# Four-layer modulated trunk with S5, mLSTM, conformer and feed-forward blocks

A Trainium2 kernel in Tile, and a series of changes to it. Each change is traced through the code, then its result is given.

The kernel runs four layers over 256 context and 256 latent tokens; each layer is a mixer (S5, mLSTM, conformer, S5) followed by a gated feed-forward block, with a scaled residual and a normalisation after each. The matrix products of the dense projections split both operands into a high and a low part and run three matmuls per term in `mm3`, accumulating in PSUM tiles. The last S5 layer is built in `s5_part`: tokens go through the DRAM tensor `ns` into `w`, are reordered into `v`, transposed and modulated into `U`, turned into per-block state increments in `ST`, and then scanned on Vector. Its context part runs as a list of steps, popped by a hook between the matmuls of the preceding `ffn`, and its latent part runs in `s5_last`. Tiles share tagged slot rings (`h`, `whl`, `w32`, `f5`), and the framework derives cross-engine waits from the traced accesses to each tile.

## The inputs

The reference program's inputs, by name, type and shape:

~~~text
x: float32 [1, 256, 1024]
c: float32 [1, 1024]
ctx: float32 [1, 256, 1024]
c_ctx: float32 [1024]
mod_w: float32 [4, 1024, 6144]
mod_b: float32 [4, 6144]
post_ln_g: float32 [4, 2, 1024]
post_ln_b: float32 [4, 2, 1024]
ffn_w_gate: float32 [4, 1024, 2816]
ffn_w_up: float32 [4, 1024, 2816]
ffn_conv_w: float32 [4, 3, 3, 2816]
ffn_conv_b: float32 [4, 2816]
ffn_w_down: float32 [4, 2816, 1024]
s5_lambda_re: float32 [2, 2, 64, 64]
s5_lambda_im: float32 [2, 2, 64, 64]
s5_log_dt: float32 [2, 2, 64]
s5_b_re: float32 [2, 2, 64, 64, 16]
s5_b_im: float32 [2, 2, 64, 64, 16]
s5_c_re: float32 [2, 2, 64, 16, 64]
s5_c_im: float32 [2, 2, 64, 16, 64]
s5_d: float32 [2, 1024]
s5_w_glu: float32 [2, 1024, 2048]
s5_b_glu: float32 [2, 2048]
ml_w_up: float32 [1, 1024, 4096]
ml_conv_w: float32 [1, 3, 2048]
ml_conv_b: float32 [1, 2048]
ml_w_q: float32 [1, 2048, 2048]
ml_w_k: float32 [1, 2048, 2048]
ml_w_v: float32 [1, 2048, 2048]
ml_w_gates: float32 [1, 3, 2048, 16]
ml_b_gates: float32 [1, 16]
ml_gn_g: float32 [1, 2048]
ml_skip: float32 [1, 2048]
ml_w_down: float32 [1, 2048, 1024]
cv_w_in: float32 [1, 1024, 2048]
cv_b_in: float32 [1, 2048]
cv_dw_w: float32 [1, 31, 1024]
cv_dw_b: float32 [1, 1024]
cv_ln_g: float32 [1, 1024]
cv_ln_b: float32 [1, 1024]
cv_w_out: float32 [1, 1024, 1024]
cv_b_out: float32 [1, 1024]
~~~

## The kernel

This version passes the check below. Parts that the changes do not touch are left out, as marked.

~~~python
import math
from collections import deque
from contextlib import ExitStack
import numpy as np
import concourse.bass as bass
import concourse.tile as tile
from concourse import mybir
F32 = mybir.dt.float32
F32R = mybir.dt.float32r
AF = mybir.ActivationFunctionType
ALU = mybir.AluOpType
P = 128
D = 1024
DEPTH = 4
KD = D // P
FH = 2816
NF = FH // P
E = 2048
KE = E // P
NH = 4
HD = 512
G = 64
GS = 16
ALPHA = (2 * DEPTH) ** 0.25
EPS = 1e-5
NEG = -1e30
TWO_PI = 2.0 * math.pi
MAGIC = 12582912.0
# ... lines 29 to 31 left out
CTX, LAT = 0, 1
NB = 64 * 64
NH16 = 6
WHL = 5
W32 = 5
NF5 = 8
NKEEP = 3
PE_TAPS = (0, -2, 2, -4, 4, -6, 6)
POOL_TAPS = (-15, 15, -14, 14, -13, 13, -12, 12)
def rd(ap):
    return ap.bitcast(F32)
def view(ap, dims, off=0):
    return bass.AP(tensor=ap.tensor, offset=ap.offset + off, ap=[list(ap.ap[0])] + [list(d) for d in dims])
class Trunk:
    def __init__(self, ctx, tc, A, out):
        self.tc, self.nc, self.A, self.out = tc, tc.nc, A, out
        ep = lambda **k: ctx.enter_context(tc.tile_pool(**k))
# ... lines 49 to 57 left out
        c = self.cp.tile([P, 560], F32, name="consts")
        nc.sync.dma_start(c, A["consts"])
        self.ident = c[:, 0:128]
        self.tri = (c[:, 128:256], c[:, 256:384])
        self.foldi, self.foldf = c[:, 384:392], c[:, 392:400]
# ... lines 63 to 68 left out
        self.lncol = self.cp.tile([P, 2 * DEPTH, 2, KD], F32, name="lncol")
        nc.sync.dma_start(self.lncol, A["lncol"])
        self.mods = {}
        cc = self.cp.tile([P, KD, 2], F32, name="ccin")
        nc.sync.dma_start(cc, A["cc"])
        self.cs = self.cp.tile([P, KD, 32], F32, name="cs")
        nc.vector.memset(self.cs, 0.0)
        nc.scalar.activation(self.cs[:, :, 0:2], cc, AF.Silu)
        self.fillers = deque()
        self.load = {"V": 0.0, "G": 0.0}
        self.lo_n = 0
        self.lo_pat = "V"
        self.last_w = None
        self.final = False
        self.pre = self.mm
        self.nf0, self.nf1, self.nf2, self.nf3 = 2, 16, 2, 2
    def fill(self, n=1):
        for _ in range(n):
            if self.fillers:
                self.fillers.popleft()()
    def drain(self):
        self.fill(len(self.fillers))
    def mm(self, name="mm"):
        return self.pm.tile([P, 512], F32, tag="mm", name=name)
    def acc(self, name="acc"):
        return self.pa.tile([P, 512], F32, tag="acc", name=name)
    def f5(self, name):
        return self.sp.tile([P, 512], F32, tag="f5", name=name, bufs=NF5)
    def slot(self, name, dt=F32):
        return self.hp.tile([P, 4096], dt, tag="h", name=name, bufs=NH16)
    def quarters(self, name, dt=F32R):
        st = {"n": 0}
        def get(_=None):
            i = st["n"] % 4
            if i == 0:
                st["t"] = self.slot(name, dt).rearrange("p (a n) -> p a n", a=4)
            st["n"] += 1
            q = st["t"][:, i]
            return q.rearrange("p (h n) -> p h n", h=2) if dt == F32R else q
        return get
    def zt(self, name):
        return self.zp.tile([P, D], F32, tag="z", name=name, bufs=4)
    def eng(self, n, rate_g=2.1, base_g=150.0, rate_v=1.04, base_v=70.0):
# ... lines 112 to 115 left out
        self.load["G"] = g
        return self.nc.gpsimd
    def lo(self, out, src, hi, e=None):
        if e is None:
            e = self.lo_pat[self.lo_n % len(self.lo_pat)]
            self.lo_n += 1
        (self.nc.vector if e == "V" else self.nc.gpsimd).tensor_tensor(out=out, in0=src, in1=rd(hi), op=ALU.subtract)
    def split(self, src, hi, lo, e=None, he="A"):
        nc = self.nc
        if he == "A":
            nc.scalar.copy(hi, src)
        elif he == "V":
            nc.vector.tensor_copy(hi, src)
        else:
            nc.gpsimd.tensor_scalar(out=hi, in0=src, scalar1=1.0, scalar2=None, op0=ALU.mult)
        self.lo(lo, src, hi, e)
    def wraw(self, src, tag="w32", bufs=W32):
        w = self.wp.tile([P, 1024], F32, tag=tag, name=tag, bufs=bufs)
        dst = w if len(src.shape) == 2 else w.rearrange("p (k n) -> p k n", k=src.shape[1])
        self.last_w = self.nc.sync.dma_start(dst, src)
        return w
    def wload(self, src):
        w = self.wraw(src)
        hl = self.wp.tile([P, 2, 1024], F32R, tag="whl", name="whl", bufs=WHL)
        self.split(w, hl[:, 0], hl[:, 1])
        return hl
    def mm3(self, ps, wh, wl, xh, xl, first, last):
        mm = self.nc.tensor.matmul
        mm(ps, wh, xh, start=first, stop=False)
        mm(ps, wh, xl, start=False, stop=False)
        mm(ps, wl, xh, start=False, stop=last)
    def dense(self, outs, X, spans):
        for a, b in spans:
            for ps, hls in outs:
                nk = len(X)
                kc = nk // len(hls)
                for k in range(nk):
                    w = hls[k // kc].rearrange("p h (k n) -> p h k n", k=kc)[:, :, k % kc]
                    x = X[k]
                    self.mm3(ps[:, a:b], w[:, 0], w[:, 1], x[:, 0, a:b], x[:, 1, a:b], k == 0, k == nk - 1)
    def natural(self, X, src, tts, emit, hook=None):
        nk = len(X)
        for half in range(2):
            accs = {t: self.acc(f"nat{t}") for t in tts}
            for k0 in range(0, nk, 2):
                hl = self.wload(src(half, k0))
                for kk in range(2):
                    x, k = X[k0 + kk], k0 + kk
                    w = hl[:, :, kk * 512:(kk + 1) * 512]
                    for t in tts:
                        ts = slice(t * P, (t + 1) * P)
                        self.mm3(accs[t], x[:, 0, ts], x[:, 1, ts], w[:, 0], w[:, 1], k == 0, k == nk - 1)
                if hook:
                    hook()
            for t in tts:
                emit(t, half, accs[t])
    def tail(self, X, src, tts, emit, end):
        nk = len(X)
        hls = [self.wload(src(k)) for k in range(nk)]
        def mms(t):
            ts = slice(t * P, (t + 1) * P)
            res = []
            for half in range(2):
                ps = self.acc(f"tl{t}")
                for k in range(nk):
                    w = hls[k][:, :, half * 512:(half + 1) * 512]
                    self.mm3(ps, X[k][:, 0, ts], X[k][:, 1, ts], w[:, 0], w[:, 1], k == 0, k == nk - 1)
                res.append(ps)
            return res
        return self.close(tts, mms, lambda t, r: [emit(t, half, r[half]) for half in range(2)], end)
    def close(self, tts, mms, emit, end, X=None):
        R, z, hdst, nxt = end
        if nxt and X is None:
            X = nxt["begin"]()
        pend, outs = None, []
        for t in tts:
            r = mms(t)
            if pend is not None:
                nxt["pair"](pend, z, X)
                pend = None
            emit(t, r)
            self.norm(z[t], z[t], D)
            outs.append(t)
            if t in (1, 3):
                if nxt:
                    pend = t // 2
            if t == 2:
                while len(outs) > 1:
                    self.post(R, z, outs.pop(0), hdst)
        if pend is not None:
            nxt["pair"](pend, z, X)
        for t in outs:
            self.post(R, z, t, hdst)
        return X
    def mod_units(self, l, order=(1, 0, 2, 4, 3, 5), ring=("w32", W32), late=False):
        nc, A = self.nc, self.A
        st = {}
        def begin():
            col = self.cp.tile([P, 6, KD, 2], F32, tag="mcol", name=f"mcol{l}", bufs=2)
            self.mods[l] = (col, self.dp.tile([4, D], F32, name=f"grow{l}"))
        def unit(v, k):
            if k == 0:
                mb = self.sp.tile([P, 256], F32, tag="mb", name="mb", bufs=1)
                nc.sync.dma_start(mb, A["modb"][l, v])
                st[v] = (mb, self.mm(f"mod{v}"))
            mb, ps = st[v]
            w = self.wraw(A["modw"][l, k * P:(k + 1) * P, v * D:(v + 1) * D], *ring)
            for q in range(4):
                nc.tensor.matmul(ps[32 * q:32 * q + 32, 0:256], self.cs[:, k, :], w[:, q * 256:(q + 1) * 256],
                                 start=(k == 0), stop=(k == KD - 1), skip_group_check=True)
        def finish(v):
            mb, ps = st.pop(v)
            col, grow = self.mods[l]
            r = self.sp.tile([P, 256], F32, tag="mrow", name=f"mrow{v}", bufs=1)
            nc.vector.scalar_tensor_tensor(out=r, in0=ps[:, 0:256], scalar=(0.0 if v in (0, 3) else 1.0),
                                           in1=mb, op0=ALU.add, op1=ALU.add)
            if v in (2, 5):
                for rr in range(2):
                    i = (0 if v == 2 else 2) + rr
                    nc.sync.dma_start(grow[i:i + 1].rearrange("o (q n) -> (o q) n", q=4), r[rr:P:32, :])
                return
            tp = self.mm(f"modt{v}")
            for hf in range(2):
                nc.tensor.transpose(tp[:, hf * P:(hf + 1) * P], r[:, hf * P:(hf + 1) * P], self.ident)
            nc.vector.tensor_copy(col[:, v].rearrange("p (q f) r -> p q f r", f=2), view(tp, [[32, 4], [128, 2], [1, 2]]))
        units = [[lambda v=v, k=k: unit(v, k) for k in range(KD)] for v in order]
        fins = [lambda v=v: finish(v) for v in order]
        if late:
            return [begin] + sum(units, []) + fins
        return [begin] + sum([u + [f] for u, f in zip(units, fins)], [])
    def ucols(self, l, sub, fold):
        nc = self.nc
        col, _ = self.mods[l]
        v = 0 if sub == 0 else 3
        if fold is None:
            return col[:, v + 1], col[:, v]
        ab = self.cp.tile([P, 2, KD, 2], F32, tag="ucol", name=f"ucol{l}{sub}", bufs=2)
        g = self.lncol[:, fold, 0, :].unsqueeze(2).to_broadcast([P, KD, 2])
        b = self.lncol[:, fold, 1, :].unsqueeze(2).to_broadcast([P, KD, 2])
        nc.vector.tensor_tensor(out=ab[:, 0], in0=col[:, v + 1], in1=g, op=ALU.mult)
        nc.vector.tensor_tensor(out=ab[:, 1], in0=col[:, v + 1], in1=b, op=ALU.mult)
        nc.vector.tensor_tensor(out=ab[:, 1], in0=ab[:, 1], in1=col[:, v], op=ALU.add)
        return ab[:, 0], ab[:, 1]
    def ut_pair(self, part, n, cols, X):
# ... lines 260 to 263 left out
        for k in range(KD):
# ... lines 265 to 267 left out
            u = self.sp.tile([P, 256], F32, tag="u2", name="u2", bufs=2)
# ... lines 269 to 277 left out
    def norm(self, dst, src, width, e="A"):
        nc = self.nc
        ns = (width + 511) // 512
        st = self.sp.tile([P, 2, 6], F32, tag="st", name="st", bufs=4)
        for i in range(ns):
            nc.vector.bn_stats(st[:, i, :], src[:, i * 512:(i + 1) * 512])
        mv = self.sp.tile([P, 4], F32, tag="mv", name="mv", bufs=4)
        nc.vector.bn_aggr(mv[:, 0:2], st[:, 0:ns, :].rearrange("p a b -> p (a b)"))
        nc.vector.tensor_scalar(out=mv[:, 1:2], in0=mv[:, 1:2], scalar1=EPS, scalar2=None, op0=ALU.add)
        nc.gpsimd.tensor_tensor(out=mv[:, 2:3], in0=mv[:, 1:2], in1=self.half, op=ALU.pow)
        nc.vector.scalar_tensor_tensor(out=mv[:, 3:4], in0=mv[:, 0:1], scalar=-1.0, in1=mv[:, 2:3],
                                       op0=ALU.mult, op1=ALU.mult)
        if e == "A":
            nc.scalar.activation(dst, src, AF.Identity, scale=mv[:, 2:3], bias=mv[:, 3:4])
        else:
            nc.vector.tensor_scalar(out=dst, in0=src, scalar1=mv[:, 2:3], scalar2=mv[:, 3:4], op0=ALU.mult, op1=ALU.add)
    def rows(self, l, sub, tts):
# ... lines 295 to 297 left out
        R = {}
# ... lines 299 to 335 left out
    def hdram(self, name):
        h = self.dp.tile([4, P, D], F32, name=name)
        return lambda t: h[t]
    def ffn(self, l, X, tts, hsrc, hdst, pool, nxt, mid=None):
        nc, A = self.nc, self.A
        lat = 0 not in tts
        spans = [(256, 512)] if lat else [(0, 512)]
        a0 = 256 if lat else 0
        hact = self.quarters("hid")
        cw = self.sp.tile([P, NF, 10], F32, tag="cw", name="cw", bufs=1)
        nc.sync.dma_start(cw, A["fconv"][l])
        z = {t: self.zt(f"z{t}") for t in tts}
        hid = {}
        def gu(fs, stag=False):
            if stag and not lat:
                outs = []
                for f in fs:
                    for j, nm in ((0, "pg"), (1, "pu")):
                        outs.append((self.mm(nm), [self.wload(A["fgu"][l, f, j])]))
                self.dense(outs, X, [(0, 256), (256, 512)])
                for i, f in enumerate(fs):
                    hid[f] = self.ffn_act(cw[:, f], outs[2 * i][0], outs[2 * i + 1][0], a0, hact)
                return
            for f in fs:
                pg, pu = self.mm("pg"), self.mm("pu")
                self.dense([(pg, [self.wload(A["fgu"][l, f, 0])])], X, spans)
                self.dense([(pu, [self.wload(A["fgu"][l, f, 1])])], X, spans)
                hid[f] = self.ffn_act(cw[:, f], pg, pu, a0, hact)
                self.fill(pool["fill"])
        def part(f0, f1, first, ts=tts, hook=None):
            def emit(t, half, ps):
                self.resid(R, z, hsrc, t, half, ps, first)
            self.natural([hid[f] for f in range(f0, f1)],
                         lambda half, k: A["fdn"][l, half, f0 + k:f0 + k + 2].rearrange("k p n -> p k n"), ts, emit, hook)
        def end(ts, hook=None):
            part(12, 18, False, ts, hook)
            if hook:
                hook(8)
            return self.tail([hid[f] for f in range(18, 22)], lambda k: A["fdn"][l, :, 18 + k].rearrange("h p n -> p h n"), ts,
                             lambda t, half, ps: self.resid(R, z, hsrc, t, half, ps, False), (R, z, hdst, nxt))
        gu((0, 1), True)
        gu(range(2, 12))
        R = self.rows(l, 1, tts)
        part(0, 12, True)
        gu(range(12, 22))
        self.drain()
        if mid is None:
            return end(tts), z
        end((0, 1))
        steps = deque(mid(z))
        def hook(n=2):
            for _ in range(min(n, len(steps))):
                steps.popleft()()
        hook(1)
        return end((2, 3), hook), z
    def ffn_act(self, w, pg, pu, a0, hact):
        nc = self.nc
        g = self.f5("gate")
        nc.scalar.copy(g[:, a0:], pg[:, a0:])
        c = self.f5("conv")
        nc.scalar.activation(c[:, a0:], pg[:, a0:], AF.Identity, scale=w[:, 4:5], bias=w[:, 9:10])
        def tap(out, src, i):
            nc.vector.scalar_tensor_tensor(out=out, in0=src, scalar=w[:, i:i + 1], in1=out, op0=ALU.mult, op1=ALU.add)
        if a0 == 0:
            tap(c[:, 1:256], g[:, 0:255], 3)
            tap(c[:, 0:255], g[:, 1:256], 5)
        cl = c[:, 256:512].rearrange("p (r w) -> p r w", r=4)
        gl = g[:, 256:512].rearrange("p (r w) -> p r w", r=4)
        for dy in (-1, 0, 1):
            for dx in (-1, 0, 1):
                if dy == 0 and dx == 0:
                    continue
                r0, r1 = max(0, -dy), 4 - max(0, dy)
                c0, c1 = max(0, -dx), 64 - max(0, dx)
                tap(cl[:, r0:r1, c0:c1], gl[:, r0 + dy:r1 + dy, c0 + dx:c1 + dx], (dy + 1) * 3 + dx + 1)
        nc.scalar.activation(g[:, a0:], c[:, a0:], AF.Gelu_apprx_tanh)
        nc.vector.tensor_tensor(out=c[:, a0:], in0=pu[:, a0:], in1=g[:, a0:], op=ALU.mult)
        x = hact()
        self.split(c[:, a0:], x[:, 0, a0:], x[:, 1, a0:], e="G")
        return x
    def conformer(self, l, X, hsrc, hdst, pool, nxt):
        nc, A = self.nc, self.A
        V = nc.vector
        hact, dact, yact = self.quarters("hx"), self.quarters("dg"), self.quarters("cvy")
        cw = self.sp.tile([P, KD, 32], F32, tag="cw", name="cvw", bufs=1)
        nc.sync.dma_start(cw, A["cvdw"])
        cb = self.sp.tile([P, KD, 4], F32, tag="cb", name="cvb", bufs=1)
# ... lines 423 to 427 left out
        def span(o):
            return max(0, -o), 256 - max(0, o)
        def conv(i, pa, pg):
# ... lines 431 to 452 left out
            def prod(dst, o):
                a, b = span(o)
                nc.scalar.activation(s2(dst)[:, :, a:b], s2(hm)[:, :, a + o:b + o], AF.Copy, scale=cw[:, i, o + 15:o + 16])
            for dst, o, e in ((c, dve_taps[0], V), (c2, dve_taps[1], V), (pacc, POOL_TAPS[0], nc.gpsimd)):
                a, b = span(o)
                gap = s2(dst)[:, :, 0:a] if a else s2(dst)[:, :, b:]
# ... lines 459 to 461 left out
            for o in POOL_TAPS[1:]:
                pr = self.f5("pr")
                a, b = span(o)
                prod(pr, o)
                nc.gpsimd.tensor_tensor(out=s2(pacc)[:, :, a:b], in0=s2(pacc)[:, :, a:b], in1=s2(pr)[:, :, a:b], op=ALU.add)
            for j, o in enumerate(dve_taps[2:]):
                a, b = span(o)
                d = c if j % 2 == 0 else c2
                V.scalar_tensor_tensor(out=s2(d)[:, :, a:b], in0=s2(hm)[:, :, a + o:b + o], scalar=cw[:, i, o + 15:o + 16],
                                       in1=s2(d)[:, :, a:b], op0=ALU.mult, op1=ALU.add)
            nc.gpsimd.tensor_tensor(out=pacc, in0=pacc, in1=c2, op=ALU.add)
            V.scalar_tensor_tensor(out=c, in0=ps, scalar=cw[:, i, 31:32], in1=c, op0=ALU.add, op1=ALU.add)
            V.tensor_tensor(out=c, in0=c, in1=pacc, op=ALU.add)
            return c
        cv = []
        for i0 in range(0, KD, 1):
            outs = [(self.mm(n), [self.wload(A["cvin"][i0, j])]) for j, n in ((0, "pa"), (1, "pg"))]
            self.dense(outs, X, [(0, 256), (256, 512)] if i0 == 0 else [(0, 512)])
            cv.append(conv(i0, outs[0][0], outs[1][0]))
            self.fill(pool["fill"])
        self.lo_pat = "V"
        z = {}
        for t in range(4):
            n = z[t] = self.zt("cvn")
            for hf in range(2):
                tp = self.mm("cvt")
                for kk in range(4):
                    nc.tensor.transpose(tp[:, kk * P:(kk + 1) * P], cv[hf * 4 + kk][:, t * P:(t + 1) * P], self.ident)
                nc.scalar.copy(n[:, hf * 512:(hf + 1) * 512], tp)
            self.norm(n, n, D, "VA"[t % 2])
        Y = []
        for k in range(KD):
            tp = self.mm("cvt2")
            for t in range(4):
                nc.tensor.transpose(tp[:, t * P:(t + 1) * P], z[t][:, k * P:(k + 1) * P], self.ident)
            u = self.f5("cvs")
            nc.scalar.activation(u, tp, AF.Silu, scale=cb[:, k, 2:3], bias=cb[:, k, 3:4])
            x = yact()
            self.split(u, x[:, 0], x[:, 1], e="V")
            Y.append(x)
        bo = self.quarters("bo", F32)()
        nc.sync.dma_start(bo, A["cv_b_out"][0:1].broadcast_to([P, D]))
        src = lambda half, k: A["cvout"][half, k:k + 2].rearrange("k p n -> p k n")
        return self.finish(l, Y, src, lambda k: A["cvout"][:, 4 + k].rearrange("h p n -> p h n"), hsrc, hdst, nxt, bo)
    def finish(self, l, Y, src, tsrc, hsrc, hdst, nxt, bias=None):
        R = self.rows(l, 0, range(4))
        z = {t: self.zt(f"z{t}") for t in range(4)}
        self.natural(Y[:-4], src, range(4), lambda t, half, ps: self.resid(R, z, hsrc, t, half, ps, True, bias))
        X = self.tail(Y[-4:], tsrc, range(4), lambda t, half, ps: self.resid(R, z, hsrc, t, half, ps, False),
                      (R, z, hdst, nxt))
        return X, z
    def mlstm(self, l, X, hsrc, hdst, pool, nxt):
        nc, A = self.nc, self.A
        V = nc.vector
# ... lines 516 to 518 left out
        mc = self.sp.tile([P, KE, 6], F32, tag="cw", name="mlcol", bufs=1)
        nc.sync.dma_start(mc, A["mlcol"])
        bg = self.sp.tile([8, 2], F32, tag="bg", name="bg", bufs=1)
        nc.sync.dma_start(bg, A["mlbg"])
        dt = lambda n, *s: self.dp.tile([*s, P, 512], F32, name=n)
        xs, bs, vs, ss = dt("xs", KE), dt("bs", KE), dt("vs", NH, 4), dt("ss", NH, 4)
        us = self.dp.tile([KD, P, 2, 512], F32, name="us")
        for k in range(KD):
            nc.sync.dma_start(us[k], rd(X[k]))
        hc = self.sp.tile([P, KE, 2], F32, tag="hc", name="hc", bufs=1)
# ... lines 529 to 556 left out
        first = [True] * 4
        def gates(which, e, rhs_list, last):
            q = e % 4
            for j, r in enumerate(rhs_list):
# ... lines 561 to 669 left out
        a8 = self.sp.tile([8, 512], F32, tag="a8", name="a8", bufs=1)
# ... lines 671 to 676 left out
        V.memset(t1, 1.0)
        def scan(out, d0, d1, init, op0, op1, bwd):
            if not bwd:
                V.tensor_tensor_scan(out=out, data0=d0, data1=d1, initial=init, op0=op0, op1=op1)
                return
            for a, b in ((0, 256), (256, 512)):
                ini = init if a == 0 else out[:, 0:1]
                rv = lambda x: view(x, [[-1, 256]], off=b - 1)
                V.tensor_tensor_scan(out=rv(out), data0=rv(d0), data1=rv(d1), initial=ini, op0=op0, op1=op1)
# ... lines 686 to 697 left out
        gm = self.cp.tile([P, 4, 2, 8], F32, name="gm")
# ... lines 699 to 704 left out
        Y = []
        yact = self.quarters("Y")
        def stage_a(hd):
# ... lines 708 to 718 left out
            VV = []
            for s in range(4):
                v = f5("vr")
                nc.sync.dma_start(v, vs[hd, s])
                if s % 2 == 0:
                    v2 = self.wp.tile([P, 2, 1024], F32R, tag="whl", name="V", bufs=WHL)
# ... lines 725 to 728 left out
        def stage_w(hd, t, ab):
# ... lines 730 to 732 left out
            den = self.sp.tile([P, 8], F32, tag="den", name="den", bufs=3)
# ... lines 734 to 764 left out
        def stage_t(t, pw, pt):
            for s in range(2 if t < 2 else 4):
                nc.tensor.transpose(pt[s][:, t * P:(t + 1) * P], pw[:, s * P:(s + 1) * P], self.ident)
        def stage_p(pt):
            PT = []
# ... lines 770 to 800 left out
        for hd in range(NH + 1):
# ... lines 802 to 814 left out
            if hd < NH:
                PT = stage_p(pt)
# ... lines 817 to 821 left out
    def s5_small(self, o, blk):
        nc, A = self.nc, self.A
        V = nc.vector
        S = [self.f5(f"s5s{i}").rearrange("p (a n) -> p a n", a=4) for i in range(3)]
# ... lines 826 to 828 left out
        crci = self.sp.tile([P, 2, 128], F32, tag="crci", name=f"crci{o}", bufs=1)
# ... lines 830 to 851 left out
        PW = [blk(f"pw{d}").rearrange("p (k r g) -> p k r g", k=8, r=2) for d in range(2)]
# ... lines 853 to 885 left out
        a8 = self.cp.tile([P, 2, 2, 2, 32], F32, tag="s5a8", name=f"s5a8_{o}", bufs=1)
# ... lines 887 to 921 left out
    def s5_params(self, S, b, qb, qc, cz):
        nc = self.nc
        V = nc.vector
# ... lines 925 to 927 left out
        X = w4(self.f5("s5x"))
# ... lines 929 to 954 left out
    def s5_g(self, S, d, b, qc, out, tmp, e, dgt):
# ... lines 956 to 958 left out
        (self.nc.gpsimd if e is self.nc.gpsimd else self.nc.sync).dma_start(dgt[b, :, d].rearrange("p (g n) -> p g n", g=8), out)
    def s5_bt(self, Bp, bt):
        nc = self.nc
        for h in range(2):
# ... lines 963 to 966 left out
    def s5_k(self, b, cz, Bp, dcol):
        nc = self.nc
        V = nc.vector
# ... lines 970 to 983 left out
    def s5_m(self, kc, Mt):
        nc = self.nc
        Mt = Mt.rearrange("p (g n) -> p g n", g=8)
        for j4 in range(2):
            tp = self.mm("mtp")
            for jj in range(4):
                w0 = (7 - (j4 * 4 + jj)) * 16
                nc.tensor.transpose(tp[:, jj * P:(jj + 1) * P], kc[:, w0:w0 + 128], self.ident)
            nc.scalar.copy(view(Mt, [[16, 4], [128, 8], [1, 16]], off=j4 * 64),
                           tp.rearrange("p (j g s) -> p j g s", j=4, g=8))
        return Mt
    def s5_scol(self, cols):
        nc = self.nc
        res = []
        for v, cv in enumerate(cols):
            sc = self.cp.tile([P, 8, KD, 2], F32, tag=f"scol{v}", name=f"scol{v}", bufs=1)
            m = self.f5("scm")[:, 0:128].rearrange("p (g n) -> p g n", g=8)
            nc.vector.tensor_tensor(out=m, in0=cv.rearrange("p k r -> p (k r)").unsqueeze(1).to_broadcast([P, 8, 2 * KD]),
                                    in1=self.gmask.unsqueeze(2).to_broadcast([P, 8, 2 * KD]), op=ALU.mult)
            ps = self.mm("scp")
            nc.tensor.matmul(ps[:, 0:P], self.rep, m.rearrange("p g n -> p (g n)"), start=True, stop=True)
            nc.vector.tensor_copy(sc.rearrange("p g k r -> p (g k r)"), ps[:, 0:P])
            res.append(sc)
        return res
    def s5_u(self, part, v, U, scol):
        nc = self.nc
        r = 1 if part == CTX else 0
        for q in range(4):
            ps = self.acc("up")
            rows = slice(32 * q, 32 * q + 32)
            for g in range(16):
                nc.tensor.transpose(ps[:, g * 32:(g + 1) * 32], v[rows, g, :], self.ident[rows, rows])
            u = U[:, q * 16:(q + 1) * 16].rearrange("p (k g) c -> p k g c", k=2)
            p4 = ps.rearrange("p (k g c) -> p k g c", k=2, g=8)
            sv = lambda x: view(x, [[2, 2], [2 * KD, 8], [0, 32]], off=q * 4 + r)
            nc.vector.tensor_tensor(out=u, in0=p4, in1=sv(scol[0]), op=ALU.mult)
            (nc.gpsimd if q % 2 else nc.vector).tensor_tensor(out=u, in0=u, in1=sv(scol[1]), op=ALU.add)
    def s5_inc(self, part, b, U, bt, ST):
        nc = self.nc
        ps = self.mm("inc")
        for gi in range(8):
            a, e, g2 = gi // 4, (gi % 4) // 2, gi % 2
            for d in range(2):
                q = 2 * d + e
                ov = view(ps[32 * q:32 * q + 32], [[128, 2], [1, 64]], off=a * 256 + g2 * 64)
                nc.tensor.matmul(ov, U[:, 8 * b + gi, :], bt[:, d, gi * P:gi * P + P], start=True, stop=True, skip_group_check=True)
        i1 = self.f5("i1")
        nc.scalar.copy(i1, ps)
        return lambda: self.s5_inct(part, b, i1, ST)
    def s5_inct(self, part, b, i1, ST):
        nc = self.nc
        p2 = self.mm("inct")
        for a in range(2):
            for ri in range(2):
                nc.tensor.transpose(view(p2, [[128, 2], [1, 64]], off=ri * 256 + a * 64),
                                    i1[:, a * 256 + ri * 128:a * 256 + ri * 128 + 128], self.ident)
        moves = [(0, 0, ST[part], 1, 31), (1, 1, ST[part], 0, 31)]
        if part == CTX:
            moves += [(0, 31, ST[LAT], 0, 1), (1, 0, ST[LAT], 31, 1)]
        for d, c0, dst, slot, n in moves:
            off = d * 2048 + slot * 64 if dst.shape[1] == 4096 else d * 64
            nc.scalar.copy(view(dst, [[32, 2], [1, 4], [64, n]], off=off + 4 * b),
                           view(p2, [[256, 2], [32, 4], [1, n]], off=d * 128 + c0))
# ... lines 1047 to 1054 left out
    def s5_scan(self, ST, a8, steps):
        V = self.nc.vector
        for k in steps:
            i, j = k % 32, (k + 1) % 32
            dp, dn = 2048 + (31 - 2 * i) * 64, 2048 + (31 - 2 * j) * 64
            prev, nxt = ST[k // 32], ST[(k + 1) // 32]
            cur = view(nxt, [[dn, 2], [32, 2], [1, 32]], off=j * 64)
            y1 = self.sp.tile([P, 2, 2, 32], F32, tag="sy1", name="sy1", bufs=2)
            y2 = self.sp.tile([P, 2, 2, 32], F32, tag="sy2", name="sy2", bufs=2)
            V.tensor_tensor(out=y1, in0=view(prev, [[dp, 2], [32, 2], [1, 32]], off=i * 64), in1=a8[:, 0], op=ALU.mult)
            V.tensor_tensor(out=y2, in0=view(prev, [[dp, 2], [-32, 2], [1, 32]], off=i * 64 + 32), in1=a8[:, 1], op=ALU.mult)
            V.tensor_tensor(out=y1, in0=y1, in1=cur, op=ALU.add)
            V.tensor_tensor(out=cur, in0=y1, in1=y2, op=ALU.add)
    def s5_st(self):
        ST = [self.slot(f"ST{i}") for i in range(2)]
# ... lines 1070 to 1072 left out
    def s5_sa(self, ST, part):
        nc = self.nc
        SA = self.slot("SA").rearrange("p (d n) -> p d n", d=2)
# ... lines 1076 to 1083 left out
    def s5_y(self, part, SA, Y0, dgt, Yx, colmajor, keep={}):
        nc = self.nc
        for ab in range(2):
            yg = self.zt("yg").rearrange("p (j a s) -> p j a s", j=8, a=8)
            for h in range(2):
                b0 = (ab * 2 + h) * 2
                gt = []
                for b in (b0, b0 + 1):
                    g = keep.get(b)
                    if g is None:
                        g = self.wp.tile([P, 2, 1024], F32, tag="whl", name="gt", bufs=WHL)
# ... lines 1095 to 1120 left out
    def glu(self, l, o, Yx):
        nc, A = self.nc, self.A
        V = nc.vector
        X = [Yx[k // 4][:, k % 4] for k in range(KD)]
        row = self.quarters("rows", F32)
        g, bias = row("g"), row("bias")
        R = dict(gl=g, gc=g, lng=row("lng"), lnb=row("lnb"))
# ... lines 1128 to 1134 left out
            def emit(t, half, gate, ps):
                hs = slice(half * 512, half * 512 + 512)
                if gate:
                    sg[t] = self.f5("sg")
                    V.tensor_tensor(out=sg[t], in0=ps, in1=bias[:, 0:512], op=ALU.add)
                    nc.scalar.activation(sg[t], sg[t], AF.Sigmoid)
                    nc.gpsimd.tensor_tensor(out=sg[t], in0=sg[t], in1=g[:, hs], op=ALU.mult)
                    return
                hr = self.f5("hr")
                nc.sync.dma_start(hr, hsrc(t)[:, hs])
                tmp = self.f5("ytmp")
                V.tensor_tensor(out=tmp, in0=ps, in1=bias[:, 512:1024], op=ALU.add)
                V.tensor_tensor(out=tmp, in0=tmp, in1=sg[t], op=ALU.mult)
                V.scalar_tensor_tensor(out=z[t][:, hs], in0=hr, scalar=ALPHA, in1=tmp, op0=ALU.mult, op1=ALU.add)
            def mms(acc, t, k, w):
                ts = slice(t * P, (t + 1) * P)
                self.mm3(acc, X[k][:, 0, ts], X[k][:, 1, ts], w[:, 0], w[:, 1], k == 0, k == KD - 1)
# ... lines 1152 to 1162 left out
                def rest(t, ks, ws):
                    for k, w in zip(ks, ws):
                        mms(accs[t], t, k, w)
# ... lines 1166 to 1179 left out
    def s5_dcol(self, o):
        dcol = self.sp.tile([P, KD], F32, tag="dcol", name="dcol", bufs=1)
        self.nc.sync.dma_start(dcol, self.A["s5d"][o])
        return dcol
    def s5_first(self, hsrc, hdst, nxt):
        nc, A, tc = self.nc, self.A, self.tc
        self.pre = self.acc
        V = nc.vector
        zt = self.zt
        dgt = self.dp.tile([8, P, 2, 1024], F32, name="dgt0")
        ST = self.s5_st()
# ... lines 1191 to 1194 left out
        S = self.s5_small(0, lambda n: pw.popleft())
# ... lines 1196 to 1199 left out
        R, Q = {}, {}
        def load(b):
            Q[b] = self.s5_load(0, b, self.f5("qb"), qcs[b % 2])
        def prep_v(b):
            self.s5_sign(*Q[b], czs[b % 2], V)
            qc, X, cz = self.s5_params(S, b, *Q[b], czs[b % 2])
            R[b] = cz, [self.s5_binc(S, d, b, X, zt("Bp"), tv, V) for d in range(2)]
        def prep_t(b):
            cz, Bp = R[b]
            bt = self.wp.tile([P, 2, 1024], F32, tag="whl", name="bt", bufs=WHL)
# ... lines 1210 to 1213 left out
        def gload(b):
            nc.gpsimd.dma_start(qcs[2 + b % 2], A["s5q"][0, b, :, 512:1024])
        def gmat(b):
# ... lines 1217 to 1222 left out
            if b >= 8 - NKEEP:
                gk = keep[b] = self.wp.tile([P, 2, 1024], F32, tag="whl", name="gt", bufs=WHL)
# ... lines 1225 to 1227 left out
        def vload(part):
            v = self.wp.tile([P, 2048], F32, tag="whl", name="v", bufs=WHL).rearrange("p (g n) -> p g n", g=16)
            nc.sync.dma_start(v, A["v0"][part])
            vs.append(v)
# ... lines 1232 to 1248 left out
        U = [U2[:, 0], U2[:, 1]]
# ... lines 1250 to 1254 left out
        for b in range(8):
            bt, kc = R.pop(b)
            tr = [self.s5_inc(part, b, U[part], bt, ST) for part in (CTX, LAT)]
            Mt = self.s5_m(kc, self.wp.tile([P, 1024], F32, tag="w32", name="Mt", bufs=W32))
# ... lines 1259 to 1272 left out
        R = part = None
        for p_ in (CTX, LAT):
# ... lines 1275 to 1277 left out
            SA = self.s5_sa(ST, p_)
# ... lines 1279 to 1294 left out
        X = nxt["begin"]()
# ... lines 1296 to 1304 left out
    def s5_prep_units(self, out):
        o = 1
        dp = lambda n, s: self.dp.tile(s, F32, name=n)
        dbt, dgt, dmt = dp("dbt", [8, P, 2, 1024]), dp("dgt", [8, P, 2, 1024]), dp("dmt", [8, P, 1024])
        st = {}
        cell = lambda p, i: p[:, i * D:i * D + D]
        def small():
            pA, pB = self.slot("pA"), self.slot("pB")
            st["c"] = [cell(p, i) for p in (pA, pB) for i in range(4)]
            pw = deque(st["c"][0:2])
            st["S"] = self.s5_small(o, lambda n: pw.popleft())
            st["dcol"] = self.s5_dcol(o)
            out.update(S=st["S"], dbt=dbt, dgt=dgt, dmt=dmt)
        V, GP = self.nc.vector, self.nc.gpsimd
        def load(b):
            qb, qc = self.s5_load(o, b, self.zt("qbc"), None)
            cz = self.f5("s5cz")
            self.s5_sign(qb, qc, cz, GP)
            st[b] = qb, qc, cz
        def params(b):
            st["p"] = self.s5_params(st["S"], b, *st.pop(b))
        def binc(b, d):
            st[f"B{d}"] = self.s5_binc(st["S"], d, b, st["p"][1], st["c"][4 + d], st["c"][2], V)
        def bt(b, d):
            self.s5_bt(st[f"B{d}"], st["c"][6])
            self.nc.scalar.dma_start(dbt[b, :, d], st["c"][6])
        def m(b):
            self.s5_m(self.s5_k(b, st["p"][2], [st["B0"], st["B1"]], st["dcol"]), st["c"][7])
            self.nc.scalar.dma_start(dmt[b], st["c"][7])
        def g(b, d):
            self.s5_g(st["S"], d, b, st["p"][0], st["c"][3], self.zt("s5t"), GP, dgt)
        def both(*fs):
            def run():
                for f in fs:
                    f()
            return run
        u = [small, lambda: load(0)]
        for b in range(8):
            P1 = lambda f, *a: (lambda: f(*a))
            u += [P1(params, b), P1(binc, b, 0), both(P1(binc, b, 1), P1(g, b, 0)),
                  both(P1(bt, b, 0), P1(g, b, 1), *([P1(load, b + 1)] if b < 7 else [])),
                  P1(bt, b, 1), P1(m, b)]
        return u
    def s5_part(self, prep, part, z):
        nc, A = self.nc, self.A
        V = nc.vector
        if part == CTX:
            prep["ns"] = self.dp.tile([512, D], F32, name="ns")
            prep["U"] = self.slot("U").rearrange("p (a g c) -> p a g c", a=2, g=G)
            cy = self.sp.tile([P, 128], F32, tag="cy", name="cy", bufs=1)
            ST = prep["ST"] = [self.slot("ST0"), cy]
            V.memset(ST[0][:, 0:64], 0.0)
            V.memset(ST[0][:, 2048 + 31 * 64:2048 + 32 * 64], 0.0)
        else:
            ST = prep["ST"]
            cy, ST[LAT] = ST[LAT], self.slot("ST1")
            V.tensor_copy(ST[LAT][:, 0:64], cy[:, 0:64])
            V.tensor_copy(ST[LAT][:, 2048 + 31 * 64:2048 + 32 * 64], cy[:, 64:128])
        ns, U = prep["ns"], prep["U"][:, part]
        ring = lambda n: self.wp.tile([P, 2048], F32, tag="whl", name=n, bufs=WHL)
        def start():
            for t in (2 * part, 2 * part + 1):
                nc.sync.dma_start(ns[t * P:(t + 1) * P], z[t])
            if part == CTX:
                w = prep["U"][:, LAT].rearrange("p g c -> p (g c)").rearrange("p (j d) -> p j d", j=8)
                src = bass.AP(tensor=ns.tensor, offset=ns.offset, ap=[[256, 4], [8 * D, 32], [D, 8], [1, 256]])
                nc.sync.dma_start(w, src)
            else:
                w = ring("w").rearrange("p (j d) -> p j d", j=8)
                for e in range(2):
                    for q in range(4):
                        src = bass.AP(tensor=ns.tensor, offset=ns.offset + (256 + e) * D + 256 * q,
                                      ap=[[2 * D, 32], [64 * D, 4], [1, 256]])
                        nc.sync.dma_start(w[32 * q:32 * q + 32, 4 * e:4 * e + 4], src)
            v = ring("v").rearrange("p (g n) -> p g n", g=16)
            V.tensor_copy(v.rearrange("p g (j s) -> p j g s", j=8), w.rearrange("p j (g s) -> p j g s", s=GS))
            self.s5_u(part, v, U, prep["scol"])
        pend = deque()
        def inc(b):
            bt = self.wp.tile([P, 2, 1024], F32, tag="whl", name="bt", bufs=WHL)
            nc.sync.dma_start(bt, prep["dbt"][b])
            pend.append(self.s5_inc(part, b, U, bt, ST))
            if b:
                pend.popleft()()
        def scan():
            pend.popleft()()
            self.s5_scan(ST, prep["S"]["a8"], range(0, 31) if part == CTX else range(31, 63))
        return [start] + [lambda b=b: inc(b) for b in range(8)] + [scan]
    def s5_last(self, prep, z, hsrc, hdst, nxt, rest=()):
        nc = self.nc
        zt = self.zt
        c8 = lambda x: x.rearrange("p (g n) -> p g n", g=8)
        for f in self.s5_part(prep, LAT, z):
            f()
        ST, U2 = prep["ST"], prep["U"]
        for u in rest:
            u()
        Y0 = self.slot("Y0")[:, 0:2048].rearrange("p (a n) -> p a n", a=16)
        for b in range(8):
            mt = c8(zt("mt"))
            nc.sync.dma_start(mt, c8(prep["dmt"][b]))
            self.s5_mu(LAT, b, U2[:, LAT], mt, Y0)
        SA = self.s5_sa(ST, LAT)
        Yx = [self.slot(f"Yx{i}", F32R).rearrange("p (q h n) -> p q h n", q=4, h=2) for i in range(2)]
        self.s5_y(LAT, SA, Y0, prep["dgt"], Yx, True)
        R, part = self.glu(3, 1, Yx)
        zs = {t: self.zt(f"z{t}") for t in (2, 3)}
        run = part((2, 3), hsrc, zs)
        for ps in range(4):
            end = run(ps)
        return self.close((2, 3), *end, (R, zs, hdst, nxt)), zs
    def next_x(self, cols):
        def begin():
            x = self.quarters("X")
            return [x() for k in range(KD)]
        return dict(begin=begin, pair=lambda part, z, X: self.ut_pair(part, z, cols(), X))
    def input_h(self):
        A = self.A
        return lambda t: A["ctx"][t * P:(t + 1) * P] if t < 2 else A["x"][(t - 2) * P:(t - 1) * P]
    def run(self):
        tc = self.tc
        lat = (2, 3)
        out = lambda t: self.out[(t - 2) * P:(t - 1) * P]
        hs = [self.input_h()] + [self.hdram(f"h{i}") for i in range(7)] + [out]
        prep = {}
        pool = dict(fill=2, vf=(2, 0, 0, 0, 0, 0, 0, 0) + (2, 2, 2, 2) * 6, z0=4, a1=4, at=2, zt=((0, 1, 0, 1), (0, 1, 0, 1), (1, 1, 1, 1), (1, 1, 1, 1), (0, 0, 0, 0)))
        pool["vfill"] = lambda: self.s5_prep_units(prep)
        pool["afill"] = lambda: self.mod_units(2)
        nx = lambda l, sub, fold: self.next_x(lambda: self.ucols(l, sub, fold))
        X, z = self.s5_first(hs[0], hs[1], nx(0, 1, 0))
        X, z = self.ffn(0, X, range(4), hs[1], hs[2], pool, nx(1, 0, 1))
        X, z = self.mlstm(1, X, hs[2], hs[3], pool, nx(1, 1, 2))
        X, z = self.ffn(1, X, range(4), hs[3], hs[4], pool, nx(2, 0, 3))
        m3 = self.mod_units(3, (1, 0, 2, 4, 3, 5))
        m3.insert(19, lambda: prep.update(scol=self.s5_scol(self.ucols(3, 0, 5))))
        self.fillers.extend(m3[:29])
        X, z = self.conformer(2, X, hs[4], hs[5], pool, nx(2, 1, 4))
        h6 = lambda t: hs[6](t) if t >= 2 else None
        _, z = self.ffn(2, X, range(4), hs[5], h6, pool, None, lambda z: self.s5_part(prep, CTX, z))
        X, z = self.s5_last(prep, z, hs[6], hs[7], nx(3, 1, 6), m3[29:])
        self.lo_pat = "VG"
        self.final = True
        self.ffn(3, X, lat, hs[7], hs[8], pool, None)
def layout(I):
    f = lambda n: np.asarray(I[n])
    c = np.ascontiguousarray
    R = {}
    R["x"], R["ctx"] = f("x")[0], f("ctx")[0]
    tok = np.stack([R["ctx"], R["x"]], 0).reshape(2, 32, 8, 4, 16, GS)
    R["v0"] = c(tok.transpose(0, 3, 1, 4, 2, 5).reshape(2, P, 16, P))
    R["cc"] = c(np.stack([f("c")[0], f("c_ctx")]).reshape(2, KD, P).transpose(2, 1, 0))
# ... lines 1456 to 1469 left out
    R["s5dt"] = c(f("s5_log_dt").reshape(2, 128))
    br, bi = (f(n).reshape(2, 2, 8, 8, 64, GS).transpose(0, 2, 4, 1, 3, 5) for n in ("s5_b_re", "s5_b_im"))
    cr, ci = (f(n).reshape(2, 2, 8, 8, GS, 64).transpose(0, 2, 5, 1, 3, 4) for n in ("s5_c_re", "s5_c_im"))
    top, bot = np.stack([br, bi, cr, ci], 3), np.stack([bi, br, ci, cr], 3)
    R["s5q"] = c(np.concatenate([top, bot], 2).reshape(2, 8, P, 1024))
# ... lines 1475 to 1513 left out
def kernel(**inputs):
# ... lines 1515 to 1518 left out
    A = {n[3:]: nc.dram_tensor(n, a.shape, mybir.dt.from_np(a.dtype), kind="ExternalInput").ap() for n, a in arrays.items()}
    out = nc.dram_tensor("out", (256, D), F32, kind="ExternalOutput").ap()
# ... lines 1521 to 1526 left out
~~~

## The check

Each version is built for the chip and then run in the instruction-level simulator with its race detector on. The run must end, and the outputs must be finite and agree with the reference within bounds. A version can fail by a data race (a PSUM bank conflict among them), a semaphore race, a deadlock, NaN or inf, wrong values, a read of memory that it has not written, or a refusal by the build. The simulator fills memory that was never written with NaN and refuses most reads of bytes that still belong to an earlier tile. Tile gives a tile its slot at its first write; tiles of one tag take their slots in the order in which the code first writes them, while other ready work may be reordered; a deadlock over slots is found when the kernel is built.

## Change 1, to the kernel above

~~~diff
--- before.py
+++ after.py
@@ -1012,7 +1012,7 @@
             ps = self.acc("up")
             rows = slice(32 * q, 32 * q + 32)
             for g in range(16):
-                nc.tensor.transpose(ps[:, g * 32:(g + 1) * 32], v[rows, g, :], self.ident[rows, rows])
+                nc.tensor.transpose(ps[:, g * 32:(g + 1) * 32], v[rows, g], self.ident[rows, rows])
             u = U[:, q * 16:(q + 1) * 16].rearrange("p (k g) c -> p k g c", k=2)
             p4 = ps.rearrange("p (k g c) -> p k g c", k=2, g=8)
             sv = lambda x: view(x, [[2, 2], [2 * KD, 8], [0, 32]], off=q * 4 + r)
@@ -1377,7 +1377,11 @@
                                       ap=[[2 * D, 32], [64 * D, 4], [1, 256]])
                         nc.sync.dma_start(w[32 * q:32 * q + 32, 4 * e:4 * e + 4], src)
             v = ring("v").rearrange("p (g n) -> p g n", g=16)
-            V.tensor_copy(v.rearrange("p g (j s) -> p j g s", j=8), w.rearrange("p j (g s) -> p j g s", s=GS))
+            vo, vi = v.rearrange("p g (j s) -> p j g s", j=8), w.rearrange("p j (g s) -> p j g s", s=GS)
+            if part == CTX:
+                nc.gpsimd.tensor_copy(vo, vi)
+            else:
+                nc.scalar.copy(vo, vi)
             self.s5_u(part, v, U, prep["scol"])
         pend = deque()
         def inc(b):
@@ -1387,14 +1391,20 @@
             if b:
                 pend.popleft()()
         def scan():
-            pend.popleft()()
             self.s5_scan(ST, prep["S"]["a8"], range(0, 31) if part == CTX else range(31, 63))
-        return [start] + [lambda b=b: inc(b) for b in range(8)] + [scan]
+        steps = [start] + [lambda b=b: inc(b) for b in range(8)] + [lambda: pend.popleft()()]
+        if part == CTX:
+            prep["scan"] = scan
+            return steps
+        return steps + [scan]
     def s5_last(self, prep, z, hsrc, hdst, nxt, rest=()):
         nc = self.nc
         zt = self.zt
         c8 = lambda x: x.rearrange("p (g n) -> p g n", g=8)
-        for f in self.s5_part(prep, LAT, z):
+        lat = self.s5_part(prep, LAT, z)
+        lat[0]()
+        prep["scan"]()
+        for f in lat[1:]:
             f()
         ST, U2 = prep["ST"], prep["U"]
         for u in rest:
~~~

The change moves the `w`-to-`v` copy in `s5_part` from Vector to GpSimd or Scalar by part, and defers the CTX `scan` until after `lat[0]()` in `s5_last`. Two things are to be checked: whether block 7's increment reaches `ST[CTX]` and `cy` before `cy` is copied into `ST[LAT]`, and whether the deferred `scan` touches only `ST0` and precedes the LAT scan.

For CTX, `steps` holds ten entries: `start`, eight `inc(b)` and `lambda: pend.popleft()()`. In `ffn`, `hook(1)` runs `start`. `part(12, 18, False, ts, hook)` then takes six `hid` tiles in pairs over two halves, so the hook is called six times and may pop 12 entries against the nine left. `inc(b)` pops block b-1 and the last entry pops block 7. `s5_inct` writes columns `4 * b` to `4 * b + 3` of each group of 32, so eight blocks cover all 128 columns of `cy` and, with the two memsets, all of `ST[CTX]`. All of this is traced before `s5_last` calls `self.s5_part(prep, LAT, z)`, so its `cy` copies wait on every write.

The deferred closure keeps the CTX `part` and walks k = 0 to 30. Both `k // 32` and `(k + 1) // 32` are 0, so of the two state tiles it touches `ST[0]` alone, although `ST[LAT]` has been replaced by then. It stands before `lat[1:]`, whose last entry starts at k = 31 and reads `ST[0]`; the read-after-write dependency orders the two scans. Both moved copies are plain fp32 copies between SBUF tiles.

Verdict: it passes the check.

Result: the version passed the check.

## Change 2, on top of change 1

~~~diff
--- before.py
+++ after.py
@@ -1391,8 +1391,9 @@
             if b:
                 pend.popleft()()
         def scan():
+            pend.popleft()()
             self.s5_scan(ST, prep["S"]["a8"], range(0, 31) if part == CTX else range(31, 63))
-        steps = [start] + [lambda b=b: inc(b) for b in range(8)] + [lambda: pend.popleft()()]
+        steps = [start] + [lambda b=b: inc(b) for b in range(8)]
         if part == CTX:
             prep["scan"] = scan
             return steps
~~~

The change moves the last `pend.popleft()()` back from the step list into `scan`, which for CTX runs from `s5_last` after `lat[0]()`. Two things are to be checked: whether every column of `cy` is written before `s5_part` for LAT copies it into `ST[LAT]`, and whether block 7's `i1` can keep its `f5` slot until the deferred `s5_inct` without blocking later `f5` tiles.

`cy` has 128 columns, and `s5_inct` for block b writes columns `4 * b` to `4 * b + 3` of each of its four groups of 32. `inc(b)` pops block b-1, so the eight `inc` steps run by `ffn` write blocks 0 to 6. Block 7's closure stays in `pend` until `scan`. `s5_last` first calls `self.s5_part(prep, LAT, z)`, whose body, outside any step, issues `V.tensor_copy(ST[LAT][:, 0:64], cy[:, 0:64])`. Columns 28 to 31 and 60 to 63 have no writer yet, because `prep["scan"]()` comes only after `lat[0]()`.

Block 7's `i1` holds one of `NF5` = 8 slots and leaves seven. Its transposes need an `mm` tile and `self.ident`, never a later `f5` tile, so no circle closes there.

The copy therefore reads columns of `cy` that were never written. The final contents of `ST[LAT]` would still come out right: `ST` is one shared list, so the late `s5_inct` finds the 4096-column tile in `ST[LAT]` and writes block 7's boundary columns over the copied ones.

Verdict: it reads memory that it has not written, or goes out of bounds.

Result: the version read memory that it had not written, or went out of bounds.

~~~text
RuntimeError: Attempt to read data for sbuf tensor cy_21852 (id: 2327) accessed memory that's partially uninitialized
~~~

## Change 3, to the kernel above

This one passes the check and is taken as given; a later change starts from it.

~~~diff
--- before.py
+++ after.py
@@ -79,7 +79,11 @@
         self.lo_n = 0
         self.lo_pat = "V"
         self.last_w = None
+        self.last_mm = None
         self.final = False
+        self.plan = (0, 0, 0, 0, 0, 1, 2, 2, 2, 3)
+        self.npre = (0, 0)
+        self.norm_e = "AAAA"
         self.pre = self.mm
         self.nf0, self.nf1, self.nf2, self.nf3 = 2, 16, 2, 2
     def fill(self, n=1):
@@ -143,7 +147,7 @@
         mm = self.nc.tensor.matmul
         mm(ps, wh, xh, start=first, stop=False)
         mm(ps, wh, xl, start=False, stop=False)
-        mm(ps, wl, xh, start=False, stop=last)
+        self.last_mm = mm(ps, wl, xh, start=False, stop=last)
     def dense(self, outs, X, spans):
         for a, b in spans:
             for ps, hls in outs:
@@ -194,7 +198,7 @@
                 nxt["pair"](pend, z, X)
                 pend = None
             emit(t, r)
-            self.norm(z[t], z[t], D)
+            self.norm(z[t], z[t], D, self.norm_e[t])
             outs.append(t)
             if t in (1, 3):
                 if nxt:
~~~

## Change 4, on top of change 3

~~~diff
--- before.py
+++ after.py
@@ -387,11 +387,14 @@
             return end(tts), z
         end((0, 1))
         steps = deque(mid(z))
-        def hook(n=2):
+        def hook(n):
             for _ in range(min(n, len(steps))):
                 steps.popleft()()
         hook(1)
-        return end((2, 3), hook), z
+        plan = deque(self.plan)
+        part(12, 22, False, (2, 3), lambda: hook(plan.popleft()))
+        self.close((2, 3), lambda t: None, lambda t, r: None, (R, z, hdst, nxt))
+        return None, z
     def ffn_act(self, w, pg, pu, a0, hact):
         nc = self.nc
         g = self.f5("gate")
@@ -482,7 +485,7 @@
             outs = [(self.mm(n), [self.wload(A["cvin"][i0, j])]) for j, n in ((0, "pa"), (1, "pg"))]
             self.dense(outs, X, [(0, 256), (256, 512)] if i0 == 0 else [(0, 512)])
             cv.append(conv(i0, outs[0][0], outs[1][0]))
-            self.fill(pool["fill"])
+            self.fill(pool["cf"])
         self.lo_pat = "V"
         z = {}
         for t in range(4):
@@ -1362,11 +1365,16 @@
         else:
             ST = prep["ST"]
             cy, ST[LAT] = ST[LAT], self.slot("ST1")
-            V.tensor_copy(ST[LAT][:, 0:64], cy[:, 0:64])
-            V.tensor_copy(ST[LAT][:, 2048 + 31 * 64:2048 + 32 * 64], cy[:, 64:128])
         ns, U = prep["ns"], prep["U"][:, part]
         ring = lambda n: self.wp.tile([P, 2048], F32, tag="whl", name=n, bufs=WHL)
+        bts = deque()
+        def btload():
+            bt = self.wp.tile([P, 2, 1024], F32, tag="whl", name="bt", bufs=WHL)
+            self.last_bt = nc.sync.dma_start(bt, prep["dbt"][len(bts)])
+            bts.append(bt)
         def start():
+            for _ in range(self.npre[part]):
+                btload()
             for t in (2 * part, 2 * part + 1):
                 nc.sync.dma_start(ns[t * P:(t + 1) * P], z[t])
             if part == CTX:
@@ -1374,20 +1382,23 @@
                 src = bass.AP(tensor=ns.tensor, offset=ns.offset, ap=[[256, 4], [8 * D, 32], [D, 8], [1, 256]])
                 nc.sync.dma_start(w, src)
             else:
-                w = ring("w").rearrange("p (j d) -> p j d", j=8)
+                w = self.slot("w")[:, 0:2048].rearrange("p (j d) -> p j d", j=8)
                 for e in range(2):
                     for q in range(4):
                         src = bass.AP(tensor=ns.tensor, offset=ns.offset + (256 + e) * D + 256 * q,
                                       ap=[[2 * D, 32], [64 * D, 4], [1, 256]])
                         nc.sync.dma_start(w[32 * q:32 * q + 32, 4 * e:4 * e + 4], src)
+            prep["w"] = w
+        def unit():
             v = ring("v").rearrange("p (g n) -> p g n", g=16)
-            V.tensor_copy(v.rearrange("p g (j s) -> p j g s", j=8), w.rearrange("p j (g s) -> p j g s", s=GS))
-            self.s5_u(part, v, U, prep["scol"])
+            nc.scalar.copy(v.rearrange("p g (j s) -> p j g s", j=8), prep["w"].rearrange("p j (g s) -> p j g s", s=GS))
+            with self.tc.issue_after(self.last_mm.ins):
+                self.s5_u(part, v, U, prep["scol"])
         pend = deque()
         def inc(b):
-            bt = self.wp.tile([P, 2, 1024], F32, tag="whl", name="bt", bufs=WHL)
-            nc.sync.dma_start(bt, prep["dbt"][b])
-            pend.append(self.s5_inc(part, b, U, bt, ST))
+            if b == len(bts):
+                btload()
+            pend.append(self.s5_inc(part, b, U, bts[b], ST))
             if b:
                 pend.popleft()()
         def scan():
@@ -1431,7 +1442,7 @@
         out = lambda t: self.out[(t - 2) * P:(t - 1) * P]
         hs = [self.input_h()] + [self.hdram(f"h{i}") for i in range(7)] + [out]
         prep = {}
-        pool = dict(fill=2, vf=(2, 0, 0, 0, 0, 0, 0, 0) + (2, 2, 2, 2) * 6, z0=4, a1=4, at=2, zt=((0, 1, 0, 1), (0, 1, 0, 1), (1, 1, 1, 1), (1, 1, 1, 1), (0, 0, 0, 0)))
+        pool = dict(fill=2, cf=2, m3=29, vf=(2, 0, 0, 0, 0, 0, 0, 0) + (2, 2, 2, 2) * 6, z0=4, a1=4, at=2, zt=((0, 1, 0, 1), (0, 1, 0, 1), (1, 1, 1, 1), (1, 1, 1, 1), (0, 0, 0, 0)))
         pool["vfill"] = lambda: self.s5_prep_units(prep)
         pool["afill"] = lambda: self.mod_units(2)
         nx = lambda l, sub, fold: self.next_x(lambda: self.ucols(l, sub, fold))
@@ -1441,11 +1452,11 @@
         X, z = self.ffn(1, X, range(4), hs[3], hs[4], pool, nx(2, 0, 3))
         m3 = self.mod_units(3, (1, 0, 2, 4, 3, 5))
         m3.insert(19, lambda: prep.update(scol=self.s5_scol(self.ucols(3, 0, 5))))
-        self.fillers.extend(m3[:29])
+        self.fillers.extend(m3[:pool["m3"]])
         X, z = self.conformer(2, X, hs[4], hs[5], pool, nx(2, 1, 4))
         h6 = lambda t: hs[6](t) if t >= 2 else None
         _, z = self.ffn(2, X, range(4), hs[5], h6, pool, None, lambda z: self.s5_part(prep, CTX, z))
-        X, z = self.s5_last(prep, z, hs[6], hs[7], nx(3, 1, 6), m3[29:])
+        X, z = self.s5_last(prep, z, hs[6], hs[7], nx(3, 1, 6), m3[pool["m3"]:])
         self.lo_pat = "VG"
         self.final = True
         self.ffn(3, X, lat, hs[7], hs[8], pool, None)
~~~

The change paces the CTX steps through `plan` in one `part(12, 22)` pass, splits `start` into `start` and `unit`, allows early `bt` loads, and drops the `cy` copies into `ST[LAT]`. Two things are to be checked: whether `unit` runs after `start` and before the first `inc` so that `U` is written, and whether `ST[LAT]` holds the carried boundary columns before the LAT scan reads them.

`start` now ends at `prep["w"] = w`, and `self.s5_u(part, v, U, prep["scol"])` stands inside `unit`. The list that `s5_part` returns is still `[start] + [lambda b=b: inc(b) for b in range(8)] + [scan]`, and no line of `s5_part` calls `unit`. In `ffn`, `hook(1)` runs `start`. `part(12, 22, ...)` calls the hook ten times, five pairs over two halves, and the sixth value of `plan`, 1, runs `inc(0)`.

For CTX, the only part of `U` that `start` writes is `prep["U"][:, LAT]`, columns 2048 to 4095 of the slot. That first write gives `U` its slot, while columns 0 to 2047 still belong to an earlier tile of tag `h`. The matmuls of `s5_inc` for block 0 read `U[:, 8 * b + gi, :]`, columns 0 to 255 of that unwritten half, and the read is refused.

The second place is a fault too. With both copies gone nothing fills columns 0 to 63 and 4032 to 4095 of `ST[LAT]`, which `s5_scan` reads as `cur` at k = 31. At k = 31 that scan first reads `ST[0]`, which depends on the CTX scan and increments and through them on the matmuls that read `U`, so the read of `U` is met first.

Verdict: it reads memory that it has not written, or goes out of bounds.

Result: the version read memory that it had not written, or went out of bounds.

~~~text
RuntimeError: Attempt to read data for sbuf tensor U_21851 (id: 2326) accessed memory that's potentially conflicting with
  - X_18999 (line 102, 
~~~

## Change 5, to the kernel above

~~~diff
--- before.py
+++ after.py
@@ -1377,7 +1377,11 @@
                                       ap=[[2 * D, 32], [64 * D, 4], [1, 256]])
                         nc.sync.dma_start(w[32 * q:32 * q + 32, 4 * e:4 * e + 4], src)
             v = ring("v").rearrange("p (g n) -> p g n", g=16)
-            V.tensor_copy(v.rearrange("p g (j s) -> p j g s", j=8), w.rearrange("p j (g s) -> p j g s", s=GS))
+            vo, vi = v.rearrange("p g (j s) -> p j g s", j=8), w.rearrange("p j (g s) -> p j g s", s=GS)
+            if part == CTX:
+                nc.gpsimd.tensor_copy(vo, vi)
+            else:
+                nc.scalar.copy(vo, vi)
             self.s5_u(part, v, U, prep["scol"])
         pend = deque()
         def inc(b):
~~~

The change moves the copy that reorders `w` into `v` in `s5_part` from Vector to GpSimd for CTX and to Scalar for LAT. Two things are to be checked: whether `vo` and `vi` lie in memory that the chosen engine can access, with patterns it copies exactly, and whether the CTX copy finishes reading `w` in `prep["U"][:, LAT]` before `s5_u` for LAT overwrites it.

`w` is filled by `nc.sync.dma_start` in both parts, and `v` takes tag `whl`, whose `bt` tiles are also DMA targets. The Trainium skill, page "PSUM — Partial Sum Buffer", says that DMA cannot touch PSUM, so both tiles are in SBUF, where GpSimd and Scalar read and write. `vo` and `vi` both have shape [128, 8, 16, 16] in fp32. Element (j, g, s) sits at g·128 + j·16 + s in `v` and at j·256 + g·16 + s in `w`. The 2048 elements match one to one, and every later step stays inside its partition's row.

For LAT, `s5_u` first writes each quarter of `U[:, LAT]` with a multiply on `nc.vector`, in a `start` that `s5_last` calls after `ffn` has run every CTX step. That multiply shares no queue with the GpSimd copy, but both access the one `U` tile, so the framework records the write-after-read and makes Vector wait. Page "GPSIMD Engine Reference" of the Trainium skill says that completion covers all eight cores, so that wait covers the whole read. The same tracking orders the DMA before the copy and the copy before the transposes of `v`.

Verdict: it passes the check.

Result: the version passed the check.
